# A change to a kernel

A Trainium2 kernel in Tile. Each change is traced through the code before it is run; then its result is given, and at the end why.

## The inputs

From the reference program:

~~~python
D_MODEL = 1024
BATCH = 1
SEQ = 1024
DEPTH = 1
HEAD_DIM = 64
D_ATTN = D_MODEL // 2
D_RWKV = D_MODEL - D_ATTN
D_MIX = D_ATTN + D_RWKV
N_ATTN_HEADS = D_ATTN // HEAD_DIM
N_RWKV_HEADS = D_RWKV // HEAD_DIM
DILATED_BRANCHES = ((128, 1), (512, 4), (2048, 16))
Q_BLOCK = 128
LORA_DECAY = 32
LORA_AAA = 32
LORA_MV = 32
LORA_GATE = 96
D_FF = 4 * D_MODEL
NORM_EPS = 1e-6
GN_EPS = 64e-5
N_SHIFT = 3 * D_RWKV + LORA_DECAY + LORA_AAA + LORA_GATE
N_COLS_FIRST = 3 * D_ATTN + N_SHIFT
N_COLS_REST = N_COLS_FIRST + LORA_MV
kernel_name = "hybrid_dilated_attn_rwkv7_sandwich"
_drawn_inputs = setup_inputs
def setup_inputs(seed: int = 0) -> dict:
    key = jax.random.key(seed)
    ks = iter(jax.random.split(key, 40))
    f32 = jnp.float32
    nrm = lambda shape, scale: jax.random.normal(next(ks), shape, f32) * scale
    gain = lambda shape: 1.0 + nrm(shape, 0.05)
    L1 = DEPTH - 1
    return {
        "x": nrm((BATCH, SEQ, D_MODEL), 1.0),
        "norm_mix_pre": gain((DEPTH, D_MODEL)),
        "norm_mix_post": gain((DEPTH, D_MODEL)),
        "norm_ffn_pre": gain((DEPTH, D_MODEL)),
        "norm_ffn_post": gain((DEPTH, D_MODEL)),
        "w_in_first": nrm((D_MODEL, N_COLS_FIRST), D_MODEL ** -0.5),
        "w_in_rest": nrm((L1, D_MODEL, N_COLS_REST), D_MODEL ** -0.5),
        "mu_shift": jax.random.uniform(next(ks), (DEPTH, N_SHIFT), f32),
        "mu_shift_mv": jax.random.uniform(next(ks), (L1, LORA_MV), f32),
        "attn_out_gain": gain((DEPTH, D_ATTN)),
        "decay_w0": jax.random.uniform(next(ks), (DEPTH, D_RWKV), f32, -5.0, 0.0),
        "decay_up": nrm((DEPTH, LORA_DECAY, D_RWKV), 0.5 * LORA_DECAY ** -0.5),
        "aaa_a0": nrm((DEPTH, D_RWKV), 0.1),
        "aaa_up": nrm((DEPTH, LORA_AAA, D_RWKV), 0.5 * LORA_AAA ** -0.5),
        "mv_v0": nrm((L1, D_RWKV), 0.5),
        "mv_up": nrm((L1, LORA_MV, D_RWKV), 0.5 * LORA_MV ** -0.5),
        "gate_up": nrm((DEPTH, LORA_GATE, D_RWKV), LORA_GATE ** -0.5),
        "k_k": 0.85 + nrm((DEPTH, D_RWKV), 0.1),
        "k_a": 1.0 + nrm((DEPTH, D_RWKV), 0.1),
        "r_k": nrm((DEPTH, N_RWKV_HEADS, HEAD_DIM), 0.1),
        "gn_w": gain((DEPTH, D_RWKV)),
        "gn_b": nrm((DEPTH, D_RWKV), 0.02),
        "w_out": nrm((DEPTH, D_MIX, D_MODEL), D_MIX ** -0.5),
        "w_ffn_up": nrm((DEPTH, D_MODEL, D_FF), D_MODEL ** -0.5),
        "w_ffn_down": nrm((DEPTH, D_FF, D_MODEL), D_FF ** -0.5),
    }
def setup_inputs(seed=0):
    import zlib
    import numpy as np
    out = dict(_drawn_inputs(seed))
    spreads = {}
    factors = {'decay_up': 5.252, 'aaa_a0': 3.836, 'gn_w': 3.302, 'gn_b': 8.0}
    for name, (base, spread) in spreads.items():
        noise = np.random.default_rng([zlib.crc32(name.encode()), seed]).standard_normal(out[name].shape)
        drawn = base * np.exp(spread * noise) if base else spread * noise
        out[name] = __import__('jax').numpy.asarray(drawn.astype(out[name].dtype))
    for name, factor in factors.items():
        out[name] = (out[name] * factor).astype(out[name].dtype)
    return out
~~~

## The kernel

This version passes the check below. Parts that the changes do not touch are left out, as marked.

~~~python
import math
import numpy as np
import concourse.bass as bass
import concourse.tile as tile
from concourse import mybir
F32 = mybir.dt.float32
F32R = mybir.dt.float32r
I32 = mybir.dt.int32
AF = mybir.ActivationFunctionType
OP = mybir.AluOpType
AX = mybir.AxisListType
PSUM = bass.MemoryType.PSUM
DRAM = bass.MemoryType.DRAM
P = 128
S = 1024
D = 1024
KB = D // P
# ... lines 18 to 26 left out
WAIT = {'mrg1.0': 26.0, 'mrg1.3': 4.0, 'mrg2.0': 15.5, 'mrg3.0': 19.5, 'vo3_1': 10.5, 'pre1.0': 9.5, 'e0': 14.5, 'mrg0.0': 29.5, 'vo0_1': 18.5, 'pre3.0': 7.0, 'ab0': 13, 'ab1': 5.0, 'norm3': 3, 'norm2': 3.5, 'vo1_0': 6, 'pre0.0': 6.5, 'vo0_0': 13.0, 'mrg1.2': 5.0, 'vo2_1': 9.5, 'pre2.0': 9.0, 'vo1_1': 6.5, 'vo2_0': 8.0, 'vo3_0': 12.0, 'mrg3.1': 3.5, 'e2': 1, 'c2.2': 1, 'pre1.3': 4, 'T4': 1, 'mrg3.3': 1, 'e4': 1.0, 'VU3': 5.5, 'c3.1': 4.0, 'c6.2': 1.5, 'EO1_1': 1, 'PE4': 5.0, 'e1.0': 2.5, 'e5': 2.5, 'pre2': 0, 'EO0_1': 2, 'e6.0': 0, 'VU7': 1.5, 'ab0.0': 1.5, 'T5': 1, 'e7': 6, 'VU1': 5, 'ab5.0': 4, 'e6': 1.0, 'c4.0': 1, 'EO4_0': 11.0, 'e5.0': 0, 'ab2.0': 2.5, 'c1.1': 2.0, 'e3': 1.5, 'EO5_1': 5, 'VU4': 7.5, 'c1.2': 1, 'ab4': 0, 'e7.0': 2.5, 'EO5_0': 2.5, 'c5.2': 1, 'c2.1': 2.5, 'T1': 5, 'ab3': 0, 'pre1': 0, 'pre2.1': 0, 'mrg2.2': 4, 'c0': 4, 'EO2_1': 3, 'e1': 0}
PRI = (300, 600, 3500, 2500)
# ... lines 29 to 31 left out
def hybrid_kernel(tc, x, par, cst, strip, win, wup_lora, gup, gnwb, grow, wout, wup, wdown, out, dbg=None):
    nc = tc.nc
    PE, V, A, G = nc.tensor, nc.vector, nc.scalar, nc.gpsimd
    dbg = dbg or {}
    def mm(o, lhsT, rhs, start=True, stop=True):
        return PE.matmul(o, lhsT, rhs, start=start, stop=stop, skip_group_check=True)
    def mm3(o, lh, ll, rh, rl, start, stop):
        mm(o, lh, rh, start, False)
        mm(o, ll, rh, False, False)
        mm(o, lh, rl, False, stop)
    with (
        tc.tile_pool(name="const", bufs=1) as cp,
        tc.tile_pool(name="stage", bufs=2) as stg,
        tc.tile_pool(name="small", bufs=2) as sm,
        tc.tile_pool(name="psum", bufs=2, space=PSUM) as ps,
        tc.tile_pool(name="dram", bufs=1, space=DRAM) as dp,
        tc.tile_pool(name="top", bufs=1, side="right") as tp,
    ):
# ... lines 50 to 54 left out
        ident = c[:, CC_ID:CC_ID + 128]
        bone = c[:, CC_BONE:CC_BONE + 2]
        mask = c[:, CC_MASK:CC_MASK + 128].rearrange("p (a t) -> p a t", a=2)
        def rsqrt(y, xin, n, nm, tg=""):
# ... lines 59 to 77 left out
            V.tensor_tensor(m, m, v_, OP.mult)
            V.scalar_tensor_tensor(y, m, 1.5, y, OP.add, OP.mult)
        r_d = dp.tile([S, 512], F32, name="r_d")
        a_d = dp.tile([P, 4, S], F32, name="a_d")
        rd_d = dp.tile([4, 4, 2, 2, P], F32, name="rd_d")
        g_d = dp.tile([S, 512], F32, name="g_d")
        x_d = dp.tile([S, D], F32, name="x_d")
        u_d = [dp.tile([P, 16 * 512], F32, name=f"u_d{i}") for i in range(7)]
        t_d = dp.tile([2, 512, S], F32, name="t_d")
# ... lines 87 to 92 stand in the diff
        z_d = [dp.tile([32, 4160], F32, name=f"z_d{i}") for i in range(2)]
        zp_d = dp.tile([8, 64, 2, 4, 2, 64], F32, name="zp_d")
        left = tc.tile_pool(name="hT", bufs=1)
        hpool = left.__enter__()
# ... lines 97 to 103 stand in the diff
            raw = stg.tile([P, KB, P], F32, name=f"wr_{nm}", tag="wr", bufs=3)
            E.dma_start(raw, src)
            hi = stg.tile([P, KB, P], F32R, name=f"wh_{nm}", tag="wh")
            lo = stg.tile([P, KB, P], F32R, name=f"wl_{nm}", tag="wl")
            A.activation(hi, raw, AF.Copy)
            return raw, hi, lo
        wslab = lambda i: win[i].rearrange("p (k m) -> p k m", k=KB)
        def proj_mm(nm, hf, hi, lo):
            pz = ps.tile([P, 512], F32, name=f"z_{nm}_{hf}", tag="z")
            ts = slice(hf * 512, hf * 512 + 512)
# ... lines 114 to 116 left out
        def proj(nm, blk, evac):
            raw, hi, lo = load_w(wslab(blk), nm)
# ... lines 119 to 126 left out
        with tc.tile_pool(name="xin", bufs=1, side="right") as xp:
# ... lines 128 to 133 left out
            def stat_x(u):
                for t in (2 * u, 2 * u + 1):
                    sq = xp.tile([P, D], mybir.dt.bfloat16, name=f"xsq{t}", tag="sq")
# ... lines 137 to 140 left out
            def turn_x(u):
                tt = slice(u * 256, u * 256 + 256)
                for q in range(4):
                    tag = "wwabcyww"[4 * (u % 2) + q]
                    pt = ps.tile([P, 2, 256], F32, name=f"xT{u}_{q}", tag=tag, bufs=2 if tag == "w" else 1)
# ... lines 146 to 178 left out
            def low2(hf):
                pz = ps.tile([P, 512], F32, name=f"z_L2_{hf}", tag="z")
                ts = slice(hf * 512, hf * 512 + 512)
# ... lines 182 to 225 left out
            th = l0.tile([32, S], F32, name="th")
# ... lines 227 to 255 left out
        def lora():
# ... lines 257 to 269 left out
            for b in range(4):
                for q, T_ in ((0, TW), (1, TA)):
# ... lines 272 to 280 left out
                        tl2 = cm
                    out_.append((t_d[q, b * P:(b + 1) * P, :], tl2))
                    if len(out_) > 1:
                        nc.sync.dma_start(*out_.pop(0))
                    yield 0.5, 1.5
            yield 0.0, 3.0
            nc.sync.dma_start(*out_.pop(0))
        def gate():
            for t in range(8):
# ... lines 290 to 296 stand in the diff
        def d_full(d, h):
            v = d[h * 16:h * 16 + 16]
            return bass.AP(tensor=v.tensor, offset=v.offset, ap=[[64, 64], [4160, 16], [1, 64]])
        def d_blk(d):
            v = d[0:32]
            return bass.AP(tensor=v.tensor, offset=v.offset, ap=[[1040, P], [64, 16], [1, 16]])
        R = {}
        own = (slice(0, 64), slice(64, 128))
        lo, hi = own
# ... lines 306 to 308 left out
        def t5(name, tag, bufs=1):
            return R["p"].tile([P, 512], F32, name=name, tag=tag, bufs=bufs)
        def bank(name, tag, shape=(P, 8, 64), bufs=1):
            return ps.tile(list(shape), F32, name=name, tag=tag, bufs=bufs)
        def norms(p):
            pst = bank(f"pst{p}", "a", (P, 512))
            for f in range(2):
                k_ = KR[4 + p, f]
                sq = t5(f"sq{p}_{f}", "Rt", 2)
# ... lines 318 to 331 left out
        def pre_pair(p):
            col = lambda base: pr[:, base + p:base + p + 1]
            PcL, BON, n2, T = R["PcL"], R["BON"], N2.pop(p), IN.pop(p)
# ... lines 335 to 422 left out
        def merge(p):
            N, zd = Ns.pop(p), z_d[p % 2]
            t16 = lambda nm, tag, bufs=1: R["p"].tile([P, 16, 64], F32, name=f"{nm}{p}", tag=tag, bufs=bufs)
            Z, X, W = t16("Z", "Z"), t16("X", "VU"), t16("W", "Zq", 2)
# ... lines 427 to 530 left out
        def unit_c(n):
            T1, T2 = st.pop(n)
            HV = HVs[n]
            Y = Ys[n] = t5(f"Y{n}", "Y", 2)
            for c_ in range(2):
# ... lines 536 to 545 left out
                VU = VUs[n]
# ... lines 547 to 550 left out
                if n < 7 or c_ == 0:
                    dst = HV[lo, 1] if c_ == 0 else HVs[n + 1][lo, 0]
# ... lines 553 to 556 left out
        def unit_g(n):
            if n == 0:
                R["gwb"] = [R["p"].tile([P, 512], F32, name=f"gw{q}", tag=f"gw{q}") for q in range(2)]
                for q in range(2):
                    nc.sync.dma_start(R["gwb"][q], gnwb[q:q + 1, :].to_broadcast([P, 512]))
            ts = slice(n * P, (n + 1) * P)
# ... lines 563 to 566 left out
            Y = Ys.pop(n)
            ysq = t5(f"ysq{n}", "ysq")
            A.activation(ysq, Y, AF.Square)
            vr = sm.tile([P, 8], F32, name=f"vr{n}", tag="vr")
            rs = sm.tile([P, 8], F32, name=f"rs{n}", tag="rs")
            V.tensor_reduce(vr, c8(ysq), axis=AX.X, op=OP.add)
            V.tensor_scalar(vr, vr, 1.0 / DH, GN_EPS, op0=OP.mult, op1=OP.add)
            rsqrt(rs, vr, 8, f"gn{n}", "g")
            V.tensor_tensor(c8(bv), c8(bv), bc(R["BON"][:, n].rearrange("p q h -> p (q h)"), 64), OP.mult)
            V.tensor_tensor(bv, bv, R["gwb"][1], OP.add)
            V.tensor_tensor(c8(Y), c8(Y), bc(rs, 64), OP.mult)
# ... lines 578 to 585 stand in the diff
            pv = bank(f"pv{p}_{hf}", "y")
            for t in range(4):
                PE.transpose(fl(pv[:, 2 * t:2 * t + 2]), zt_[:, t * P:(t + 1) * P], ident)
# ... lines 589 to 596 stand in the diff
            for d, src in ((v_d, vt), (vc_d, vc)):
                nc.sync.dma_start(d[hf * 512:hf * 512 + 512, p * P:(p + 1) * P].rearrange("(t q) m -> q t m", q=P),
                                  src.rearrange("p (t m) -> p t m", t=4))
            yield 0.0, 2.5
# ... lines 601 to 606 stand in the diff
                        last[0] = sm.tile([P, 1], F32, name=f"car_{nm}", tag="carry")
                    shift_evac(zt_, pz, hf, pr[:, PC_MU + i:PC_MU + i + 1], mu1[:, i:i + 1], last[0])
                else:
                    A.activation(zt_, pz, AF.Copy)
                if i < 8:
                    KR[i, hf] = zt_
# ... lines 613 to 619 stand in the diff
                j = next((j for j, t in enumerate(todo) if t[3] is None or t[3] in done), None)
                if j is None:
                    return None
                u = todo.pop(j)
                raw, hi_, lo_ = load_w(wslab(2 + u[1]), u[0], A)
                for q in (slice(0, 4), slice(4, 8)):
                    V.tensor_tensor(lo_[:, q], raw[:, q], hi_[:, q].bitcast(F32), OP.subtract)
                return u, hi_, lo_
            nxt = None
            while todo or nxt:
                nxt = nxt or pick()
                if not nxt:
                    yield None
                    continue
                (nm, i, shift, _), hi_, lo_ = nxt
                nxt = pick()
                ev = proj_spill(nm, i, shift)
                for hf in range(2):
                    pz = ps.tile([P, 512], F32, name=f"z_{nm}_{hf}", tag="z")
                    ts = slice(hf * 512, hf * 512 + 512)
                    for k in range(KB):
                        mm3(pz, hi_[:, k, :], lo_[:, k, :], hT[:, 0, k, ts], hT[:, 1, k, ts], k == 0, k == KB - 1)
# ... lines 642 to 651 stand in the diff
                    if all(x[0] in done for x in map(pre, j[2])):
                        jobs.remove(j)
                        live.append([max([done[x] + d for x, d in map(pre, j[2])] + [0.0]) + WAIT.get(j[0], j[3]), j, None, 0, ()])
                live.sort(key=lambda e: order[e[1][0]])
                for e in live:
                    if e[0] <= now and all(x in done and done[x] + d <= now for x, d in e[4]):
                        if e[2] is None:
                            e[2] = e[1][1]()
                        with tc.high_priority(offset=e[1][4]):
                            got = next(e[2], None)
                        if got is None:
                            done[e[1][0]] = now
                            live.remove(e)
                        else:
                            now += got[0]
                            e[0] = now + WAIT.get(f"{e[1][0]}.{e[3]}", got[1])
                            e[3] += 1
                            if len(got) > 2 and got[2]:
                                done[got[2]] = now
# ... lines 671 to 684 stand in the diff
            R["ctx"] = tc.tile_pool(name="rwkv", bufs=1, side="right")
            R["p"] = R["ctx"].__enter__()
            R["PcL"] = R["p"].tile([64, 16, 4, 2], F32, name="PcL")
            R["BON"] = R["p"].tile([P, 8, 4, 2], F32, name="BON")
            yield 0.0, 0.0
        def open_tr():
            R["TR"] = [trp.tile([P, 2, 4, 2, 2, 64], F32, name=f"TR{i}", tag=f"TR{i}") for i in range(2)]
            for i in range(2):
                G.memset(R["TR"][i][hi].rearrange("p c q h s m -> p (c q h) s m")[:, :, 1, :], 0.0)
            yield 0.0, 0.0
        todo = [(f"{n}{p}", 4 * j + p, True, need if p > 1 else None) for p in range(4)
# ... lines 696 to 699 left out
        jobs = [("lora", lora, [], 8.0, 0), ("open", open_units, ["lora"], 0.0, 0)]
# ... lines 701 to 711 left out
        jobs.append(("tr", open_tr, ["gate"], 0.0, 0))
        vos = [f"vo{p}_{hf}" for p in range(4) for hf in range(2)]
        for n in range(8):
            jobs.append((f"ld{n + 4}", lambda n=n: unit_ld(n), {0: ["pre3", "tr"], 1: ["P0"], 2: ["mrg3"], 3: ["P1"]}.get(n, [f"P{n - 2}"]), 0.0 if n else 3.0, PRI[1]))
            jobs.append((f"zl{n}", lambda n=n: unit_zl(n), [f"e{n - 2}"] if n > 1 else ["mrg3"], 0.0 if n > 1 else 3.0, PRI[1]))
            jobs.append((f"hv{n}", lambda n=n: unit_hv(n), vos + ([f"C{n - 2}"] if n > 1 else ["pre3"]), 1.0, PRI[2]))
            jobs.append((f"vu{n}", lambda n=n: unit_vu(n), vos + ([f"C{n - 2}"] if n > 1 else ["mrg3"]), 1.0, PRI[2]))
            jobs.append((f"ab{n}", lambda n=n: unit_ab(n, st), [f"ld{n + 4}"] + ([f"C{n - 2}"] if n > 1 else []), 0.0, PRI[1]))
            jobs.append((f"e{n}", lambda n=n: unit_e(n, st), [(f"h{n}", 1.0), f"zl{n}"] + ([f"e{n - 1}"] if n else []), 0.0, PRI[1]))
# ... lines 721 to 729 stand in the diff
        w2_ctx = tc.tile_pool(name="w2", bufs=4, side="right")
        w2p = w2_ctx.__enter__()
        at_ctx = tc.tile_pool(name="attn", bufs=2, side="right")
# ... lines 733 to 820 stand in the diff
            nc.sync.dma_start(raw, wout[k * P:(k + 1) * P, :])
            w = WO[k] = pool.tile([P, 2, D], F32R, name=f"WO{k}", tag=tag, bufs=4)
            if k < 4:
                ga = pr[:, PC_GATT + k:PC_GATT + k + 1]
                A.activation(w[:, 0], raw, AF.Copy, scale=ga)
                V.scalar_tensor_tensor(w[:, 1], raw, ga, w[:, 0].bitcast(F32), OP.mult, OP.subtract)
# ... lines 827 to 861 stand in the diff
            mx = stg.tile([P, 2, 4, P], F32R, name=f"mxr{t}", tag="wh")
            A.activation(mx[:, 0], pt, AF.Copy)
            V.tensor_tensor(mx[:, 1], pt, mx[:, 0].bitcast(F32), OP.subtract)
            return mx
        def half_a(t):
            m = mp.tile([P, 4, P], F32, name=f"ma{t}", tag="ma")
            nc.sync.dma_start(m, a_d[:, :, (t ^ 1) * P:(t ^ 1) * P + P])
            mx = stg.tile([P, 2, 4, P], F32R, name=f"mxa{t}", tag="wl")
            A.activation(mx[:, 0], m, AF.Copy)
            V.tensor_tensor(mx[:, 1], m, mx[:, 0].bitcast(F32), OP.subtract)
            return mx
        def half_mm(t, pm, mx, k0, first, last):
            for n in range(2):
                ns = slice(n * 512, n * 512 + 512)
                for k in range(4):
                    w = WO[k0 + k]
                    mm3(pm[n], mx[:, 0, k], mx[:, 1, k], w[:, 0, ns], w[:, 1, ns], first and k == 0, last and k == 3)
        def mix_x1(t, pm, y=None):
            tt = slice(t * P, (t + 1) * P)
            xt = stg.tile([P, D], F32, name=f"xr{t}", tag="wr", bufs=3)
            nc.sync.dma_start(xt, x[tt, :])
            st = sm.tile([P, 8], F32, name=f"st{t}", tag="st", bufs=4)
# ... lines 884 to 890 stand in the diff
                for n in range(2):
                    V.scalar_tensor_tensor(src[n], pm[n], sa[:, 1, t:t + 1], src[n], OP.mult, OP.add)
            for n in range(2):
                A.activation(jm, src[n], AF.Square, accum_out=st[:, 2 + n:3 + n])
            V.tensor_tensor(st[:, 2:3], st[:, 2:3], st[:, 3:4], OP.add)
            if joint:
                V.tensor_tensor(st[:, 2:3], st[:, 2:3], sa[:, 3, t:t + 1], OP.mult)
            rstd1(st[:, 4:5], st[:, 2:3], f"m{t}")
            if joint:
                V.tensor_tensor(st[:, 4:5], st[:, 4:5], sa[:, 1, t:t + 1], OP.mult)
            for n in range(2):
                ns = slice(n * 512, n * 512 + 512)
# ... lines 903 to 912 left out
        def mix_h2(t, yg, between=None):
            h = t // 4
            qs = slice((t % 4) * P, (t % 4 + 1) * P)
            f = lambda z: z[:, :, qs]
            pt = []
            for q in range(2):
                pt.append(ps.tile([P, 4, P], F32, name=f"h2t{t}_{q}", tag="cy"[q], bufs=1))
# ... lines 920 to 923 left out
            if h == 0:
                for q in range(2):
                    last = V.tensor_tensor(HB[q, 0][:, 1, :, qs], pt[q], HB[q, 0].bitcast(F32)[:, 0, :, qs], OP.subtract)
                return last
            B11, B21 = HB[0, 0].bitcast(F32), HB[1, 0].bitcast(F32)
            V.tensor_tensor(f(T1), pt[0], B11[:, 0, :, qs], OP.subtract)
            V.tensor_tensor(f(T1), f(T1), B11[:, 1, :, qs], OP.subtract)
            V.tensor_tensor(f(T2), pt[1], f(T1), OP.subtract)
            if between:
                between()
            V.tensor_tensor(HB[1, 1][:, 1, :, qs], pt[1], HB[1, 1].bitcast(F32)[:, 0, :, qs], OP.subtract)
            V.tensor_tensor(f(T3), f(T2), B11[:, 0, :, qs], OP.subtract)
            V.tensor_tensor(f(T3), f(T3), B11[:, 1, :, qs], OP.subtract)
            V.tensor_tensor(f(T4), B21[:, 0, :, qs], f(T2), OP.subtract)
# ... lines 938 to 952 stand in the diff
        V.tensor_reduce(sa[:, 0, :], pq, axis=AX.X, op=OP.add)
        V.tensor_scalar(sa[:, 0, :], sa[:, 0, :], 1.0 / 512, NORM_EPS, op0=OP.mult, op1=OP.add)
        rsqrt(sa[:, 1, :], sa[:, 0, :], 8, "a", "wa")
        V.tensor_tensor(sa[:, 2, :], sa[:, 0, :], sa[:, 1, :], OP.mult)
        V.tensor_tensor(sa[:, 3, :], sa[:, 1, :], sa[:, 1, :], OP.mult)
        at_ctx.__exit__(None, None, None)
        if "A" in dbg:
            nc.sync.dma_start(dbg["A"], a_d)
        h2_ctx = tc.tile_pool(name="h2", bufs=1, side="right")
        h2p = h2_ctx.__enter__()
        HB = {(q, h): h2p.tile([P, 2, 4, 512], F32R, name=f"HB{q}{h}") for q, h in ((0, 0), (1, 0), (1, 1))}
        T2, T1, T3, T4 = (h2p.tile([P, 4, 512], F32, name=f"T{k}", tag="T", bufs=5) for k in (2, 1, 3, 4))
        ygs = {}
        ax = {0: half_a(ORD[0])}
        pms[0] = pm_new(ORD[0], "ww")
        pms[1] = pm_new(ORD[1], "bc")
        pe_order = tc.manual_schedule(engines={mybir.EngineType.PE})
# ... lines 970 to 987 left out
        def bank(nm, tag):
            return ps.tile([P, 512], F32, name=nm, tag=tag, bufs=2 if tag in "zw" else 1)
        def split_w(raw, nm, E=V, pool=None):
            w = (pool or w2p).tile([P, 2, D], F32R, name=f"wo{nm}", tag="w2" if pool is None else "wx", bufs=4 if pool is None else 3)
# ... lines 992 to 995 left out
        def up_raw(cb, nm):
            raw = stg.tile([P, D], F32, name=f"wr_up{nm}", tag="wr", bufs=3)
# ... lines 998 to 1000 left out
            s21 = stg.tile([P, D], F32, name=f"s21_{j}", tag="wh")
# ... lines 1002 to 1028 left out
        TS = {k: [t] for k, t in ((2, T2), (1, T1), (3, T3), (4, T4))}
        early_, late = slice(0, 384), slice(384, 512)
        for k, v in TS.items():
            v.append(tp.tile([P, 4, 512], F32R, name=f"T{k}h", tag="woA", bufs=4))
            A.activation(v[1][:, :, early_], v[0][:, :, early_], AF.Copy)
        def t_low(k, qs, E):
            raw, hi, lo = TS[k]
            E.tensor_tensor(lo[:, :, qs], raw[:, :, qs], hi.bitcast(F32)[:, :, qs], OP.subtract)
        new_low = lambda k: TS[k].append(h2p.tile([P, 4, 512], F32R, name=f"T{k}l", tag="T", bufs=5))
# ... lines 1038 to 1041 left out
        raw = up_raw(4, "e2")
        W1[2] = [stg.tile([P, D], F32R, name=f"w12{q}", tag=("wh", "wl")[q]) for q in range(2)]
        A.activation(W1[2][0], raw, AF.Copy)
        V.tensor_tensor(W1[2][1], raw, W1[2][0].bitcast(F32), OP.subtract)
        def t2_late():
            A.activation(TS[2][1][:, :, late], T2[:, :, late], AF.Copy)
            t_low(2, late, V)
        mix_h2(ORD[7], ygs.pop(7), t2_late)
        up_first(2, W1[2])
        for k in (1, 3, 4):
            A.activation(TS[k][1][:, :, late], TS[k][0][:, :, late], AF.Copy)
            new_low(k)
# ... lines 1054 to 1059 stand in the diff
            def evac(nm, src, add=None):
                u = fp.tile([P, 512], F32, name=f"u{nm}", tag="uq", bufs=8)
                r = fp.tile([P, 512], F32, name=f"r{nm}", tag="r", bufs=2)
                if add is not None:
                    V.tensor_tensor(u, src, add, OP.add)
                    src = u
                A.activation(r, src, AF.Relu)
                V.scalar_tensor_tensor(u, src, 0.0, r, OP.max, OP.mult)
                return u
            def keep(nm, src):
# ... lines 1070 to 1077 left out
            def up_last(j, ws, c11):
                X = XB[j]
                s2, s1, s3, s4, a22 = ws
                prod(X, s2, HT[2], False)
                Z = bank(f"Z{j}", ZT[j % 2])
# ... lines 1083 to 1092 left out
                S = [fp.tile([P, 512], F32, name=f"S{k}_{j}", tag="uq", bufs=8) for k in (1, 2, 3, 4)]
# ... lines 1094 to 1122 left out
        with tc.tile_pool(name="ffd", bufs=1) as fp:
# ... lines 1124 to 1161 left out
                ur = stg.tile([P, D], F32, name=f"ur{i}_{g}", tag="wr", bufs=3)
# ... lines 1163 to 1276 left out
def kernel(**inputs):
# ... lines 1278 to 1282 left out
    for name in _INS:
        a = np.ascontiguousarray(t[name])
        arrays[f"in_{name}_dram"] = a
        args.append(nc.dram_tensor(f"in_{name}_dram", a.shape, mybir.dt.from_np(a.dtype), kind="ExternalInput").ap())
    args.append(nc.dram_tensor("out_0_dram", (S, D), F32, kind="ExternalOutput").ap())
# ... lines 1288 to 1291 left out
~~~

## The check

Each version is built for the chip and then run in the instruction-level simulator with its race detector on. The run must end, and the outputs must be finite and agree with the reference within bounds. A version can fail by a data race, a semaphore race, a deadlock, NaN or inf, wrong values, a read of memory that it has not written, or a refusal by the build. The simulator fills memory that was never written with NaN and refuses most reads of bytes that still belong to an earlier tile. Tile gives a tile its slot at its first write; tiles of one tag take their slots in the order in which the code first writes them, while other ready work may be reordered; a deadlock over slots is found when the kernel is built.

## Change 1, to the kernel above

~~~diff
--- before.py
+++ after.py
@@ -87,6 +87,7 @@
         zs_d = dp.tile([24, P, S], F32, name="zs_d")
         ar_d = dp.tile([8, P, 2, 4, P], F32, name="ar_d")
         bk_d = dp.tile([8, P, 2, 4, P], F32, name="bk_d")
+        qk_d = dp.tile([8, 2, P, S], F32R, name="qk_d")
         v_d = dp.tile([S, 512], F32, name="v_d")
         vc_d = dp.tile([S, 512], F32, name="vc_d")
         n_d = [dp.tile([32, 4160], F32, name=f"n_d{i}") for i in range(2)]
@@ -97,7 +98,7 @@
         hT = hpool.tile([P, 2, KB, S], F32R, name="hT", tag="big")
         ev_ctx = tc.tile_pool(name="ev", bufs=2)
         evp = ev_ctx.__enter__()
-        evb = [3]
+        evb = [4]
         def gcopy(dst, src):
             G.tensor_scalar(dst, src, 1.0, 0.0, op0=OP.mult, op1=OP.add)
         def load_w(src, nm, E=nc.sync):
@@ -290,7 +291,7 @@
                 pg = ps.tile([P, 512], F32, name=f"g{t}", tag="w")
                 tt = slice(t * P, (t + 1) * P)
                 mm3(pg, sgh[:, tt], sgl[:, tt], gh, gl, True, True)
-                go = evp.tile([P, 512], F32, name=f"go{t}", tag="ev", bufs=3)
+                go = evp.tile([P, 512], F32, name=f"go{t}", tag="ev", bufs=4)
                 A.activation(go, pg, AF.Copy)
                 nc.scalar.dma_start(g_d[t * P:(t + 1) * P, :], go)
                 yield 0.7, 0.7
@@ -578,8 +579,9 @@
             V.tensor_tensor(Y, Y, R["gwb"][0], OP.mult)
             V.tensor_tensor(Y, Y, bv, OP.add)
             V.tensor_tensor(Y, Y, gg, OP.mult)
-            yield 0.0, 11.0
-            nc.sync.dma_start(r_d[ts, :], Y)
+            if n < 6:
+                yield 0.0, 11.0
+            (nc.sync if n < 6 else A).dma_start(r_d[ts, :], Y)
             yield 0.0, 0.0
         def v_out(p, hf):
             zt_ = VZ.pop((p, hf))
@@ -589,8 +591,8 @@
             mv = sm.tile([P, 8], F32, name=f"mv{p}_{hf}", tag="mv")
             V.tensor_reduce(mv, pv, axis=AX.X, op=OP.add)
             V.tensor_scalar(mv, mv, 1.0 / DH, None, op0=OP.mult)
-            vt = evp.tile([P, 512], F32, name=f"vt{p}_{hf}", tag="ev", bufs=3)
-            vc = evp.tile([P, 512], F32, name=f"vc{p}_{hf}", tag="ev", bufs=3)
+            vt = evp.tile([P, 512], F32, name=f"vt{p}_{hf}", tag="ev", bufs=4)
+            vc = evp.tile([P, 512], F32, name=f"vc{p}_{hf}", tag="ev", bufs=4)
             A.activation(c8(vt), pv, AF.Copy)
             V.tensor_tensor(c8(vc), pv, bc(mv, 64), OP.subtract)
             yield 0.5, 3.0
@@ -601,6 +603,15 @@
         def proj_spill(nm, i, shift):
             last = [None]
             def ev(hf, pz):
+                hs_ = slice(hf * 512, hf * 512 + 512)
+                if 12 <= i < 20:
+                    sc = -0.125 if i < 16 else 1.0
+                    zh, zl_ = (evp.tile([P, 512], F32R, name=f"ev{c_}_{nm}_{hf}", tag="ev", bufs=evb[0]) for c_ in "hl")
+                    A.activation(zh, pz, AF.Copy, scale=sc)
+                    V.scalar_tensor_tensor(zl_, pz, sc, zh.bitcast(F32), OP.mult, OP.subtract)
+                    for j, t in enumerate((zh, zl_)):
+                        A.dma_start(qk_d[i - 12, j, :, hs_], t)
+                    return
                 zt_ = evp.tile([P, 512], F32, name=f"ev_{nm}_{hf}", tag="ev" if i >= 8 else "kr", bufs=evb[0] if i >= 8 else 8)
                 if shift:
                     if hf == 0:
@@ -613,7 +624,7 @@
                 elif i < 12:
                     VZ[i - 8, hf] = zt_
                 else:
-                    A.dma_start(zs_d[i, :, hf * 512:hf * 512 + 512], zt_)
+                    A.dma_start(zs_d[i, :, hs_], zt_)
             return ev
         def slabs(todo, done):
             def pick():
@@ -642,10 +653,10 @@
                         if k == KB - 1:
                             ev(hf, pz)
                         yield 0.7, [f"{nm}_{hf}", nm][:1 + hf] if k == KB - 1 else []
-        def drive(todo, jobs):
-            now, done, live = 0.0, {}, []
+        def drive(jobs, z, done):
+            now, live = 0.0, []
             pre = lambda x: x if isinstance(x, tuple) else (x, 0.0)
-            z = slabs(todo, done)
+            order = {j[0]: i for i, j in enumerate(jobs)}
             jobs = list(jobs)
             while jobs or live:
                 for j in list(jobs):
@@ -671,14 +682,15 @@
                             e[4] = got[3] if len(got) > 3 else ()
                         break
                 else:
-                    step = next(z, None)
-                    if step is None:
+                    step = next(z, "end")
+                    if step == "end" and "z" not in done:
+                        done["z"] = now
+                    elif step in ("end", None):
                         now = min(max([e[0]] + [done[x] + d for x, d in e[4]]) for e in live if all(x in done for x, d in e[4]))
                     else:
                         now += step[0]
                         for nm in step[1]:
                             done[nm] = now
-            return z
         def open_units():
             lp_ctx.__exit__(None, None, None)
             l0_ctx.__exit__(None, None, None)
@@ -721,9 +733,11 @@
             jobs.append((f"c{n}", lambda n=n: unit_c(n), [(f"ab{n}", WAIT.get(f"T{n}", 5.0)), "mrg3", (f"hv{n}", 4.0)] + ([(f"C{n - 1}", WAIT.get(f"H{n}", 1.8))] if n else [])
                          + ([f"g{n - 2}"] if n > 1 else []), 0.0, PRI[2]))
             jobs.append((f"g{n}", lambda n=n: unit_g(n), [f"g{n - 1}", f"c{n - 1}"] if n else ["mrg3"], 0.0, 0))
-        order = {j[0]: i for i, j in enumerate(jobs)}
-        with tc.manual_schedule(engines={mybir.EngineType.PE, mybir.EngineType.SP}):
-            rest = drive(todo, jobs)
+        pe_order = tc.manual_schedule(engines={mybir.EngineType.PE, mybir.EngineType.SP})
+        pe_order.__enter__()
+        done = {}
+        rest = slabs(todo, done)
+        drive(jobs, rest, done)
         R["ctx"].__exit__(None, None, None)
         tr_ctx.__exit__(None, None, None)
         ev_ctx.__exit__(None, None, None)
@@ -733,88 +747,115 @@
         ap_ = evp = at_ctx.__enter__()
         evb[0] = 2
         sa = cp.tile([P, 9, 8], F32, name="sa")[:, 0:4]
-        stripT = ap_.tile([P, S], F32, name="stripT", bufs=1)
-        sqa = ap_.tile([P, S], F32, name="sqa", bufs=1)
-        nc.sync.dma_start(stripT, strip)
-        last_av = [None]
-        def attn_pair(p):
-            Q, K_ = [], []
-            for src, T_, sc in ((12, Q, -0.125), (16, K_, 1.0)):
-                raw = stg.tile([P, S], F32, name=f"{'qk'[src > 12]}r{p}", tag="wr", bufs=3)
-                nc.sync.dma_start(raw, zs_d[src + p])
-                th, tl = (ap_.tile([P, S], F32R, name=f"{'qk'[src > 12]}{c_}{p}", tag=f"{'qk'[src > 12]}{c_}") for c_ in "hl")
-                A.activation(th, raw, AF.Copy, scale=sc)
-                V.scalar_tensor_tensor(tl, raw, sc, th.bitcast(F32), OP.mult, OP.subtract)
-                T_ += [th, tl]
+        aset = {q: ap_ for q in (0, 2)}
+        at, sx, ptt, pot = {}, {}, {}, {}
+        def at_load(p):
+            at[p] = []
+            for h in range(2):
+                t3 = [aset[p].tile([P, S], F32R, name=f"{nm}{p}_{h}", tag=f"{nm}{h}", bufs=1) for nm in ("qs", "kh", "kl")]
+                at[p].append(t3)
+                hs_ = slice(64 * h, 64 * h + 64)
+                for d in range(2):
+                    nc.sync.dma_start(t3[0][own[d]], qk_d[p, d, hs_, :])
+                for j in range(2):
+                    for d in range(2):
+                        nc.sync.dma_start(t3[1 + j][own[d]], qk_d[4 + p, j, hs_, :])
+            if p == 0:
+                nc.sync.dma_start(stripT, strip)
+            yield 0.0, 0.0
+        def at_vt(p):
             vT = stg.tile([P, S], F32, name=f"vT{p}", tag="wr", bufs=3)
             nc.sync.dma_start(vT, zs_d[20 + p])
-            Vt = ap_.tile([P, 8, P], F32, name=f"Vt{p}", tag="Vt", bufs=1)
+            yield 0.0, 4.5
+            Vt = ap_.tile([P, 8, P], F32, name=f"Vt{p}", tag="Vt", bufs=2)
+            at[p, "v"] = Vt
             for q in range(2):
-                pt = ps.tile([P, 4, P], F32, name=f"vt{p}_{q}", tag="yb"[q], bufs=1)
+                pt = ps.tile([P, 4, P], F32, name=f"vt{p}_{q}", tag="z")
                 for t in range(4):
                     PE.transpose(pt[:, t], vT[:, (4 * q + t) * P:(4 * q + t + 1) * P], ident)
                 A.activation(Vt[:, 4 * q:4 * q + 4, :], pt, AF.Copy)
-            def av(g, PTs, rb):
-                po = ps.tile([P, 512], F32, name=f"po{p}_{g}", tag="by"[g % 2], bufs=1)[:, 0:256]
-                for j in [0, 2 * g + 1] + list(range(1, 2 * g + 1)):
-                    n = 128 if j > 2 * g else 256
-                    for h in range(2):
-                        last_av[0] = mm(po[own[h], 0:n], Vt[:, j, h * 64:h * 64 + 64], PTs[h][:, 256 * j:256 * j + n], j == 0, j == 2 * g or g == 0)
-                cols = slice(256 * g, 256 * g + 256)
-                ao = ap_.tile([P, 512], F32, name=f"ao{p}_{g}", tag="ev")[:, 0:256]
-                V.tensor_tensor(ao, po, rb, OP.mult)
-                nc.sync.dma_start(a_d[:, p, cols], ao)
-                if p == 0:
-                    A.activation(sqa[:, cols], ao, AF.Square)
+                yield 0.45, 0.0
+        def at_s(p, i):
+            w, n = P * (i + 1), 8 * p + i
+            nbk = 1 if w <= 512 else 2
+            sx[n] = [ap_.tile([P, S], F32, name=f"S{p}_{i}_{h}", tag="S", bufs=4) for h in range(2)]
+            mn = [sm.tile([P, 2], F32, name=f"mn{p}_{i}_{h}", tag="mn", bufs=4) for h in range(2)]
+            if i % 2 == 0:
+                at[p, "den"] = sm.tile([P, 8, 2], F32, name=f"den{p}_{i // 2}", tag="den")[:, 0:2]
+            den = at[p, "den"]
+            for k in range(nbk):
+                lo_, hi_ = 512 * k, min(w, 512 * k + 512)
+                so = S - w + lo_
+                for h in range(2):
+                    qs, kh, kl = at[p][h]
+                    pS = ps.tile([P, 512], F32, name=f"pS{p}_{i}_{h}_{k}", tag="w")
+                    for q, kk_ in enumerate((kh, kl)):
+                        mm(pS[:, :hi_ - lo_], qs[:, i * P:(i + 1) * P], kk_[:, lo_:hi_], q == 0, q == 1)
+                    V.tensor_tensor_reduce(sx[n][h][:, lo_:hi_], pS[:, :hi_ - lo_], stripT[:, so:so + hi_ - lo_], 1.0,
+                                           3e38 if k == 0 else mn[h][:, 0:1], OP.add, OP.min, accum_out=mn[h][:, k:k + 1])
+                if k < nbk - 1:
+                    yield 0.92, 1.5
+            for h in range(2):
+                A.activation(sx[n][h][:, :w], sx[n][h][:, :w], AF.Exp, scale=-1.0, bias=mn[h][:, nbk - 1:nbk],
+                             accum_out=den[:, h, 1 - i % 2:2 - i % 2])
+            yield 4 * 0.00045 * (hi_ - lo_), 0.0
+        def at_t(p, i):
+            w, n, g = P * (i + 1), 8 * p + i, i // 2
+            nbk = 1 if w <= 512 else 2
+            if i % 2 == 0:
+                ptt[p, g] = [ap_.tile([P, 1920 if g % 2 else 1408], F32, name=f"PT{p}_{g}_{h}", tag=f"PT{g % 2}") for h in range(2)]
+            o = P * (2 * g + 1 - i)
+            for h in range(2):
+                PT = ptt[p, g][h]
+                for k in range(nbk):
+                    nb_ = min(4, i + 1 - 4 * k)
+                    bk_ = k if nbk == 2 else h
+                    pt = ps.tile([P, 4, P], F32, name=f"pT{p}_{i}_{h}_{k}", tag="ac"[bk_], bufs=1)
+                    for j in range(nb_):
+                        PE.transpose(pt[:, j], sx[n][h][:, (4 * k + j) * P:(4 * k + j + 1) * P], ident)
+                    f = (4 * k + nb_ - 1) * 256 + o
+                    dst = PT[:, 4 * k * 256 + o:f + P] if nb_ == 1 else PT.rearrange("p (j c) -> p j c", c=P)[:, (4 * k * 256 + o) // P:f // P + 1:2]
+                    if bk_ == 0:
+                        A.activation(dst, pt[:, 0:nb_], AF.Copy)
+                    else:
+                        V.tensor_copy(dst, pt[:, 0:nb_])
+                if h == 0:
+                    yield 0.105 * (i + 1), max(0.5 + 0.00088 * w, 1.5 if nbk == 2 else 0.0) - 0.105 * (i + 1)
                 else:
-                    sq = ap_.tile([P, 256], F32, name=f"sqa{p}_{g}", tag="sq", bufs=1)
-                    A.activation(sq, ao, AF.Square)
-                    V.tensor_tensor(sqa[:, cols], sqa[:, cols], sq, OP.add)
-            pend = []
-            for g in range(4):
-                PTs = [ap_.tile([P, 1920 if g % 2 else 1408], F32, name=f"PT{p}_{g}_{h}", tag=f"PT{g % 2}") for h in range(2)]
-                den = sm.tile([P, 8, 2], F32, name=f"den{p}_{g}", tag="den")[:, 0:2]
-                for i in (2 * g, 2 * g + 1):
-                    w = P * (i + 1)
-                    nbk = 1 if w <= 512 else 2
-                    Sx = [ap_.tile([P, 512 * nbk], F32, name=f"S{p}_{i}_{h}", tag=f"S{nbk}") for h in range(2)]
-                    mn = [sm.tile([P, 2], F32, name=f"mn{p}_{i}_{h}", tag="mn", bufs=4) for h in range(2)]
-                    for k in range(nbk):
-                        lo_, hi_ = 512 * k, min(w, 512 * k + 512)
-                        so = S - w + lo_
-                        pS = [ps.tile([P, 512], F32, name=f"pS{p}_{i}_{h}_{k}", tag="w") for h in range(2)]
-                        for q, (a_, b_) in enumerate(((1, 0), (0, 0), (0, 1))):
-                            for h in range(2):
-                                mm(pS[h][:, :hi_ - lo_], Q[a_][own[h], i * P:(i + 1) * P], K_[b_][own[h], lo_:hi_], q == 0, q == 2)
-                        for h in range(2):
-                            V.tensor_tensor_reduce(Sx[h][:, lo_:hi_], pS[h][:, :hi_ - lo_], stripT[:, so:so + hi_ - lo_], 1.0,
-                                                   3e38 if k == 0 else mn[h][:, 0:1], OP.add, OP.min,
-                                                   accum_out=mn[h][:, k:k + 1])
-                    for h in range(2):
-                        A.activation(Sx[h][:, :w], Sx[h][:, :w], AF.Exp, scale=-1.0, bias=mn[h][:, nbk - 1:nbk],
-                                     accum_out=den[:, h, 1 - i % 2:2 - i % 2])
-                        o = P * (2 * g + 1 - i)
-                        for k in range(nbk):
-                            nb_ = min(4, i + 1 - 4 * k)
-                            pt = ps.tile([P, 4, P], F32, name=f"pT{p}_{i}_{h}_{k}", tag="ac"[k], bufs=1)
-                            for j in range(nb_):
-                                PE.transpose(pt[:, j], Sx[h][:, (4 * k + j) * P:(4 * k + j + 1) * P], ident)
-                            f = (4 * k + nb_ - 1) * 256 + o
-                            dst = PTs[h][:, 4 * k * 256 + o:f + P] if nb_ == 1 else PTs[h].rearrange("p (j c) -> p j c", c=P)[:, (4 * k * 256 + o) // P:f // P + 1:2]
-                            if k == 0 and (h == 0 or nbk == 2):
-                                A.activation(dst, pt[:, 0:nb_], AF.Copy)
-                            else:
-                                V.tensor_copy(dst, pt[:, 0:nb_])
-                    if i % 2 == 0 and pend:
-                        av(*pend.pop(0))
-                rden = sm.tile([P, 8, 2], F32, name=f"rden{p}_{g}", tag="rden")[:, 0:2]
-                V.reciprocal(rden, den)
-                nc.sync.dma_start(rd_d[p, g].rearrange("h s q -> q h s"), rden)
-                rb = ap_.tile([P, 256], F32, name=f"rb{p}_{g}", tag="rb", bufs=1)
+                    yield 0.105 * (i + 1), 0.0
+            del sx[n]
+        def at_r(p, g):
+            rden = sm.tile([P, 8, 2], F32, name=f"rden{p}_{g}", tag="rden")[:, 0:2]
+            V.reciprocal(rden, at[p, "den"])
+            nc.sync.dma_start(rd_d[p, g].rearrange("h s q -> q h s"), rden)
+            yield 0.0, 3.0, None, ((f"V{4 * p + g - 1}", 0.0),) if p or g else ()
+            rb = at[p, "rb", g] = ap_.tile([P, 256], F32, name=f"rb{p}_{g}", tag="rb", bufs=1)
+            for h in range(2):
+                nc.sync.dma_start(rb[own[h]], rd_d[p, g, h:h + 1].rearrange("o s q -> o (s q)").to_broadcast([64, 256]))
+            yield 0.0, 0.0
+        def at_v(p, g):
+            Vt, PTs = at[p, "v"], ptt.pop((p, g))
+            po = ps.tile([P, 512], F32, name=f"po{p}_{g}", tag="by"[g % 2], bufs=1)[:, 0:256]
+            js = [0, 2 * g + 1] + list(range(1, 2 * g + 1))
+            for x, j in enumerate(js):
+                n = 128 if j > 2 * g else 256
                 for h in range(2):
-                    nc.sync.dma_start(rb[own[h]], rd_d[p, g, h:h + 1].rearrange("o s q -> o (s q)").to_broadcast([64, 256]))
-                pend.append((g, PTs, rb))
-            av(*pend.pop(0))
+                    mm(po[own[h], 0:n], Vt[:, j, h * 64:h * 64 + 64], PTs[h][:, 256 * j:256 * j + n], j == 0, j == 2 * g or g == 0)
+                if x == 4 and g == 3:
+                    yield 2.1, 0.0
+            yield 0.47 * (2 * g + 1) + 0.25 - (2.1 if g == 3 else 0.0), 0.6, f"v{4 * p + g}", ((f"R{4 * p + g}", 3.5),)
+            cols = slice(256 * g, 256 * g + 256)
+            ao = ap_.tile([P, 512], F32, name=f"ao{p}_{g}", tag="ev")[:, 0:256]
+            V.tensor_tensor(ao, po, at.pop((p, "rb", g)), OP.mult)
+            if p == 0:
+                A.activation(sqa[:, cols], ao, AF.Square)
+            else:
+                sq = ap_.tile([P, 256], F32, name=f"sqa{p}_{g}", tag="sq", bufs=1)
+                A.activation(sq, ao, AF.Square)
+                V.tensor_tensor(sqa[:, cols], sqa[:, cols], sq, OP.add)
+            yield 0.0, 1.0
+            nc.sync.dma_start(a_d[:, p, cols], ao)
+            yield 0.0, 0.0
         WO = {}
         def load_wo(k, pool, tag):
             raw = stg.tile([P, D], F32, name=f"wo{k}", tag="wr", bufs=3)
@@ -827,35 +868,86 @@
             else:
                 A.activation(w[:, 0], raw, AF.Copy)
                 V.tensor_tensor(w[:, 1], raw, w[:, 0].bitcast(F32), OP.subtract)
-        for p in range(3):
-            with tc.high_priority(offset=PRI[3]):
-                attn_pair(p)
-            if p == 0:
-                for _ in rest:
-                    pass
-            else:
-                load_wo(2 + 2 * p, w2p, "w2")
-                load_wo(3 + 2 * p, w2p, "w2")
-        left.__exit__(None, None, None)
+        def wo_job(k):
+            load_wo(k, w2p if k > 3 else M["tp"], "w2" if k > 3 else "woA")
+            yield 0.0, 0.0
+        ORD = [0, 4, 1, 5, 2, 6, 3, 7]
+        M, part = {}, {}
+        def open_left():
+            left.__exit__(None, None, None)
+            for nm, bufs in (("tcomb", 1), ("mixy", 2), ("attn1", 1)):
+                M[nm] = tc.tile_pool(name=nm, bufs=bufs)
+                M[nm + "_p"] = M[nm].__enter__()
+            M["tp"], M["yp"] = M["tcomb_p"], M["mixy_p"]
+            aset[1] = aset[3] = M["attn1_p"]
+            yield 0.0, 0.0
+        def r_ahead(i):
+            t = ORD[i]
+            m = w2p.tile([P, 512], F32, name=f"mr{t}", tag="mr", bufs=1)
+            nc.sync.dma_start(m, r_d[t * P:(t + 1) * P, :])
+            yield 0.0, 4.5
+            pt = ps.tile([P, 4, P], F32, name=f"mxtr{t}", tag="z")
+            for j in range(4):
+                PE.transpose(pt[:, j], m[:, j * P:(j + 1) * P], ident)
+            mx = stg.tile([P, 2, 4, P], F32R, name=f"mxr{t}", tag="wh")
+            A.activation(mx[:, 0], pt, AF.Copy)
+            V.tensor_tensor(mx[:, 1], pt, mx[:, 0].bitcast(F32), OP.subtract)
+            yield 0.45, 2.5
+            y = part[i] = M["yp"].tile([P, D], F32, name=f"y{t}", tag="y")
+            for n in range(2):
+                ns = slice(n * 512, n * 512 + 512)
+                pm = ps.tile([P, 512], F32, name=f"pm{t}_{n}", tag="z")
+                for k in range(4):
+                    w = WO[4 + k]
+                    mm3(pm, mx[:, 0, k], mx[:, 1, k], w[:, 0, ns], w[:, 1, ns], k == 0, k == 3)
+                    if k % 2 == 1:
+                        if k == 3:
+                            A.activation(y[:, ns], pm, AF.Copy)
+                        yield 1.36, 0.0
+        jobs = [("L0", lambda: at_load(0), [], 0.0, PRI[3])]
+        for n in range(32):
+            p, i = n // 8, n % 8
+            w = P * (i + 1)
+            jobs.append((f"S{n}", lambda p=p, i=i: at_s(p, i), [(f"L{p}", WAIT.get(f"L{p}", 6.0) if i == 0 else 0.0)] + ([(f"S{n - 1}", WAIT.get(f"w{n}", 1.7))] if n else [])
+                         + ([f"T{n - 2}"] if n > 1 else []), 0.0, PRI[3]))
+        jobs.append(("left", open_left, ["z"], 0.0, PRI[3]))
+        for n in range(32):
+            p, i, g = n // 8, n % 8, n % 8 // 2
+            w = P * (i + 1)
+            G = n // 2
+            jobs.append((f"T{n}", lambda p=p, i=i: at_t(p, i), [(f"S{n}", WAIT.get(f"X{n}", 1.9 + 0.00088 * w))] + ([(f"T{n - 1}", WAIT.get(f"t{n}", 0.8))] if n else [])
+                         + ([f"v{G - 2}"] if G > 1 else []), 0.0, PRI[3]))
+            if i % 2 == 1:
+                jobs.append((f"R{G}", lambda p=p, g=g: at_r(p, g), [(f"S{n}", 3.6 + 0.0018 * w)], 0.0, PRI[3]))
+                jobs.append((f"V{G}", lambda p=p, g=g: at_v(p, g), [(f"T{n}", WAIT.get(f"V{G}", 1.3)), f"VT{p}"] + ([f"V{G - 2}"] if G > 1 else []), 0.0, PRI[3]))
+            if i == 0:
+                jobs.append((f"VT{p}", lambda p=p: at_vt(p), [f"S{max(n - 3, 0)}"] + ([f"v{4 * p - 5}"] if p > 1 else []), 0.0, PRI[3]))
+            if i == 0 and p:
+                jobs.append((f"L{p}", lambda p=p: at_load(p), ["left"] if p == 1 else [f"S{n - 9}"], 0.0, PRI[3]))
+            if n in (8, 10, 12, 14, 20, 22, 24, 26):
+                k = 4 + (n - 8) // 2 if n < 16 else (n - 20) // 2
+                jobs.append((f"wo{k}", lambda k=k: wo_job(k), [f"S{n}"] + (["left"] if k < 4 else []), 0.0, 0))
+        for i in range(2):
+            jobs.append((f"ra{i}", lambda i=i: r_ahead(i), [("wo7", 6.0), ["S18", "ra0"][i]], 0.0, 0))
+        stripT = ap_.tile([P, S], F32, name="stripT", bufs=1)
+        sqa = ap_.tile([P, S], F32, name="sqa", bufs=1)
+        drive(jobs, rest, {})
+        pe_order.__exit__(None, None, None)
+        M["attn1"].__exit__(None, None, None)
         if "R" in dbg:
             nc.sync.dma_start(dbg["R"], r_d)
-        tp_ctx = tc.tile_pool(name="tcomb", bufs=1)
-        tp = tp_ctx.__enter__()
+        tp, tp_ctx = M["tp"], M["tcomb"]
         mix_ctx = tc.tile_pool(name="mix", bufs=2)
         mp = mix_ctx.__enter__()
-        for k in range(4):
-            load_wo(k, tp, "woA")
         gpM = mp.tile([P, D], F32, name="gpM", bufs=1)
         nc.sync.dma_start(gpM, grow[1:2, :].to_broadcast([P, D]))
         gF = mp.tile([P, D], F32, name="gF", bufs=1)
         nc.sync.dma_start(gF, grow[2:3, :].to_broadcast([P, D]))
         BF = mybir.dt.bfloat16
-        ORD = [0, 4, 1, 5, 2, 6, 3, 7]
-        def half_r(t, tag, scaled=True):
+        def half_r(t, tag):
             m = w2p.tile([P, 512], F32, name=f"mr{t}", tag="mr", bufs=1)
             nc.sync.dma_start(m, r_d[t * P:(t + 1) * P, :])
-            if scaled:
-                A.activation(m, m, AF.Copy, scale=sa[:, 2, t:t + 1])
+            A.activation(m, m, AF.Copy, scale=sa[:, 2, t:t + 1])
             pt = ps.tile([P, 4, P], F32, name=f"mxtr{t}", tag=tag, bufs=2 if tag in "zw" else 1)
             for j in range(4):
                 PE.transpose(pt[:, j], m[:, j * P:(j + 1) * P], ident)
@@ -884,7 +976,7 @@
             jm = mp.tile([P, D], BF, name=f"jm{t}", tag="jh", bufs=1)[:, 0:512]
             joint = y is None
             if joint:
-                y = mp.tile([P, D], F32, name=f"y{t}", tag="y")
+                y = M["yp"].tile([P, D], F32, name=f"y{t}", tag="y")
                 src = pm
             else:
                 src = [y[:, n * 512:n * 512 + 512] for n in range(2)]
@@ -938,15 +1030,7 @@
             V.tensor_tensor(f(T4), B21[:, 1, :, qs], f(T4), OP.add)
         def pm_new(t, tags):
             return [ps.tile([P, 512], F32, name=f"pm{t}_{n}", tag=tags[n], bufs=2 if tags[n] in "zw" else 1) for n in range(2)]
-        with tc.high_priority(offset=PRI[3]):
-            attn_pair(3)
-        rx, part, pms = {0: half_r(ORD[0], "z", False), 1: half_r(ORD[1], "z", False)}, {}, {}
-        for i in range(2):
-            pr_ = pm_new(ORD[i], "zz")
-            half_mm(ORD[i], pr_, rx.pop(i), 4, True, True)
-            part[i] = mp.tile([P, D], F32, name=f"y{ORD[i]}", tag="y")
-            for n in range(2):
-                A.activation(part[i][:, n * 512:n * 512 + 512], pr_[n], AF.Copy)
+        rx, pms = {}, {}
         pq = ps.tile([P, 8, 2], F32, name="pq", tag="a", bufs=1)
         for t in range(8):
             mm(pq[:, t ^ 1], sqa[:, t * P:(t + 1) * P], bone)
@@ -1054,6 +1138,7 @@
             t_low(k, slice(0, 512), V)
         HT = {k: v[1:] for k, v in TS.items()}
         mix_ctx.__exit__(None, None, None)
+        M["mixy"].__exit__(None, None, None)
         if "x1" in dbg:
             nc.sync.dma_start(dbg["x1"], x_d)
         with tc.tile_pool(name="ffn", bufs=1) as fp:
~~~

### Trace

1. Hunks in order.
 - `qk_d`: new DRAM tile `[8,2,P,S]` in F32R.
 - `evb` 3→4, and the tag "ev" `bufs` 3→4 in `gate` and `v_out`.
 - `unit_g`: for n≥6, no delay, and the `r_d` store goes on the ACT queue.
 - `proj_spill`: slabs 12..19 are split to F32R `zh`, `zl_` and stored in `qk_d`.
 - `drive`: takes the generator and `done`, and marks "z".
 - PE/SP manual schedule held open over both drives.
 - Attention rewritten as jobs `at_load`, `at_vt`, `at_s`, `at_t`, `at_r`, `at_v`, with tags qs/kh/kl, S, PT0/1, den, rb, ev and PSUM w, a, c, b, y, z.
 - Output weights and `r_ahead` become jobs; pools tcomb, mixy, attn1 open inside a job.
 - A loop assigns `G = n // 2`.
 - `half_r` loses `scaled`; `y` moves to `M["yp"]`; mixy is closed after mix.

2. Ring "ev", first drive. Each producer fills its tile and then stores it. With `evb = [4]` and `bufs=4` in all three places the depth is consistent. One q/k evacuation takes two slots, `zh` and `zl_`; both are written and sent before `return`, so no slot is held for a later trace point. In the second drive `evb[0] = 2` and `evp` is the attention pool, whose depth is 2, the same as `ao`. This closes.

3. `unit_g` store. For n=7, `Y` is read by `A.dma_start(r_d[ts, :], Y)`. Later `r_ahead` reads rows of `r_d` for t=0 and t=4 through `nc.sync.dma_start(m, r_d[...])`. Does a queue change lose the order? Tile tracks the DRAM tile's accesses and generates the semaphores, so a read of the same rows waits for the store's completion.

4. Scheduler termination. In the second drive `done` is `{}`, while `slabs` keeps the old dictionary for `t[3] in done`. The first drive ran until `jobs or live` was empty, so any job named there is in the old one. When the generator ends, `step == "end" and "z" not in done` sets "z"; "left" needs "z", L1 needs "left", and S8 needs L1. Before that, S0..S7 need only L0, S and T. First trip: L0, S0, T0 and S1. Middle: R5 waits after its first yield for V4; V4 waits for R4, which waits for V3, and the chain falls to R0 with `()`. Last: V15 needs T31, VT3, V13 and R15. No cycle appears.

5. Slot order in attention.
 - "S" has 4 slots, two tiles per n; S_n lists `T{n - 2}`, whose transposes have by then been traced.
 - PT0/PT1 hold two tiles each; T lists `v{G - 2}`, marked only after the matmuls that read them.
 - `rb` has one slot; R's second half waits for the preceding V.
 - `den` has two. R0's reciprocal becomes eligible 4.06 after S1. S2 takes at least 1.7+0.69 and T2 another 2.24, so T2 starts at 4.63 or later, and S4, which opens the third `den`, needs T2. R0 is earlier in the job order, so it goes first.
 - Banks: w 2, z 2, a, b, c, y make 8. An open slab holds one z bank while `at_vt` fills and evacuates the other within a step.

6. PT shape, g=3, i=7: o = 0, k=1, nb_=4, so f = 7·256 = 1792, ending at 1920, the tile's width. For g=2, i=5, f = 1280 and the end is 1408. Both fit. In `at_s`, `qs` stacks q high on partitions 0-63 and q low on 64-127, while `kh` and `kl` each repeat on both halves; the two matmuls sum all four products.

7. Pools. `left` exits only after "z", when the slabs' last reads of `hT` are traced. Then tcomb, mixy and attn1 open; attn1 exits, mix opens, mix exits and mixy exits. That is stack order.

8. `G = n // 2` stands in the body of `hybrid_kernel`, where `G` was `nc.gpsimd`. Who uses `G` afterwards? `open_tr` has `G.memset`, but it ran in the first drive. `gcopy` uses `G.tensor_scalar`, and no printed line calls it. The printed later calls `t_low(2, late, V)` and `t_low(k, slice(0, 512), V)` pass V. A left-out use of `G` would break on an integer; no printed line does, so this stays open as a risk.

9. Operands of the new DMAs. The stores are
 `A.dma_start(qk_d[i - 12, j, :, hs_], t)`
 where `t` is `zh` or `zl_`, F32R in SBUF, and `qk_d` is F32R in DRAM. The loads are
 `nc.sync.dma_start(t3[0][own[d]], qk_d[p, d, hs_, :])`
 and the same into `t3[1 + j]`, all F32R. The queues are ACT and SP, both HWDGE. Is this a plain copy because the names on both sides match? The Trainium skill's DMA page (DMA: Bandwidth & Descriptors) says otherwise: a float32r source is taken as float32, so a destination of float32r is always a cast. A cast in DMA belongs to the GpSimd queue only, and the page says this split is enforced at build time.

10. Does a view undo it? In the compute lines `zh.bitcast(F32)` appears, but the DMA takes `t`, the uncast tile, and `qk_d[...]` is sliced with no bitcast. The loads' destinations are likewise bare slices. The other printed DMAs go to F32 tiles: `raw` in `load_w`, `m` in `half_a`, `vT` from `zs_d`; the F32R copies of `raw` and `m` are made afterwards by compute instructions. So the change introduces the first printed F32R destination, on 16 stores per k-index pair of halves (8 slabs × 2 halves × 2 parts = 32 in all) and on 6 loads per head.

11. Which is met first? If a q/k slab is traced in the first drive, its `A.dma_start` into `qk_d` is refused there; otherwise L0 or the first q/k slab is refused in the second drive. Either precedes the possible `G` failure in the mix or FFN part. Neither depends on a schedule.

12. Weighing. Slot order, banks, job graph and shapes hold on the printed lines. The F32R DMAs on HWDGE queues conflict with a stated build-time rule on every schedule, and the rebinding of `G` adds a possible second refusal. The forecast is that the build refuses the kernel at a DMA whose destination is float32r.

Verdict before the run: the build refuses it (chance of passing: 24 in 100).

### Result

The version was refused by the build.

~~~text
ValueError: only gpsimd can initiate dmas that cast (dtypes that differ, or float32r to float32r), but attempted to cast in_=AP(tensor=Tile(name='evh_aq0_0_2544', shape=VecI64([128, 512]), dtype=dt.float32r, base_partition=0, manual_sbuf_range=None, manual_base_name=None, donated_from=None), offset=0, ap=[[512, 128], [1, 512]], const_val=None, runtime_checks=(), dep_tracking_offset=None) to out=AP(tensor=Tile(name='qk_d_96', shape=VecI64([8, 2, 128, 1024]), dtype=dt.float32r, base_partition=0, manual_sbuf_range=None, manual_base_name=None, donated_from=None), offset=0, ap=[[1024, 128], [1, 512]], const_val=None, runtime_checks=(), dep_tracking_offset=None)
  line 740, in hybrid_kernel: drive(jobs, rest, done)
  line 685, in drive: step = next(z, "end")
  line 654, in slabs: ev(hf, pz)
  line 613, in ev: A.dma_start(qk_d[i - 12, j, :, hs_], t)
~~~

## Trying a fix

Step 9 found it. The message's `in_`, `evh_aq0_0_2544`, is `zh` of slab `aq0`, and its `out`, `qk_d_96`, is the DRAM tile; both are float32r, and the line is `A.dma_start(qk_d[i - 12, j, :, hs_], t)`. The SP loads in `at_load` share the slip.

~~~diff
--- before.py
+++ after.py
@@ -88,5 +88,5 @@
         ar_d = dp.tile([8, P, 2, 4, P], F32, name="ar_d")
         bk_d = dp.tile([8, P, 2, 4, P], F32, name="bk_d")
-        qk_d = dp.tile([8, 2, P, S], F32R, name="qk_d")
+        qk_d = dp.tile([8, 2, P, S], F32, name="qk_d")
         v_d = dp.tile([S, 512], F32, name="v_d")
         vc_d = dp.tile([S, 512], F32, name="vc_d")
@@ -611,5 +611,5 @@
                     V.scalar_tensor_tensor(zl_, pz, sc, zh.bitcast(F32), OP.mult, OP.subtract)
                     for j, t in enumerate((zh, zl_)):
-                        A.dma_start(qk_d[i - 12, j, :, hs_], t)
+                        A.dma_start(qk_d[i - 12, j, :, hs_], t.bitcast(F32))
                     return
                 zt_ = evp.tile([P, 512], F32, name=f"ev_{nm}_{hf}", tag="ev" if i >= 8 else "kr", bufs=evb[0] if i >= 8 else 8)
@@ -757,8 +757,8 @@
                 hs_ = slice(64 * h, 64 * h + 64)
                 for d in range(2):
-                    nc.sync.dma_start(t3[0][own[d]], qk_d[p, d, hs_, :])
+                    nc.gpsimd.dma_start(t3[0][own[d]], qk_d[p, d, hs_, :])
                 for j in range(2):
                     for d in range(2):
-                        nc.sync.dma_start(t3[1 + j][own[d]], qk_d[4 + p, j, hs_, :])
+                        nc.gpsimd.dma_start(t3[1 + j][own[d]], qk_d[4 + p, j, hs_, :])
             if p == 0:
                 nc.sync.dma_start(stripT, strip)
@@ -915,10 +915,10 @@
             p, i, g = n // 8, n % 8, n % 8 // 2
             w = P * (i + 1)
-            G = n // 2
+            grp_ = n // 2
             jobs.append((f"T{n}", lambda p=p, i=i: at_t(p, i), [(f"S{n}", WAIT.get(f"X{n}", 1.9 + 0.00088 * w))] + ([(f"T{n - 1}", WAIT.get(f"t{n}", 0.8))] if n else [])
-                         + ([f"v{G - 2}"] if G > 1 else []), 0.0, PRI[3]))
+                         + ([f"v{grp_ - 2}"] if grp_ > 1 else []), 0.0, PRI[3]))
             if i % 2 == 1:
-                jobs.append((f"R{G}", lambda p=p, g=g: at_r(p, g), [(f"S{n}", 3.6 + 0.0018 * w)], 0.0, PRI[3]))
-                jobs.append((f"V{G}", lambda p=p, g=g: at_v(p, g), [(f"T{n}", WAIT.get(f"V{G}", 1.3)), f"VT{p}"] + ([f"V{G - 2}"] if G > 1 else []), 0.0, PRI[3]))
+                jobs.append((f"R{grp_}", lambda p=p, g=g: at_r(p, g), [(f"S{n}", 3.6 + 0.0018 * w)], 0.0, PRI[3]))
+                jobs.append((f"V{grp_}", lambda p=p, g=g: at_v(p, g), [(f"T{n}", WAIT.get(f"V{grp_}", 1.3)), f"VT{p}"] + ([f"V{grp_ - 2}"] if grp_ > 1 else []), 0.0, PRI[3]))
             if i == 0:
                 jobs.append((f"VT{p}", lambda p=p: at_vt(p), [f"S{max(n - 3, 0)}"] + ([f"v{4 * p - 5}"] if p > 1 else []), 0.0, PRI[3]))
~~~

The stores become float32 to float32 and carry the same bits. The loads, which must write float32r tiles for the matmuls, move to GpSimd, where a cast is allowed. The renamed loop variable keeps `G` as the engine, closing the risk of step 8. Pool is outside the manual schedule, so the loads may be placed differently. Slot order and the space for the pools opened inside `open_left` are the faults that the first one may have hidden. Chance of passing: 69 in 100.

The patched version read memory that it had not written, or went out of bounds.

~~~text
RuntimeError: Attempt to read data for sbuf tensor den0_1_5127 (id: 505) accessed memory that's partially uninitialized
~~~

### A second try, on top of the first

The run shows that the cast fault is gone: the build now passes, and a fault that it hid appears. The message names `den0_1_5127`, the sum tile that `at_s(0, 2)` opens for group 1, as partially uninitialized when read. `at_s` stores each such tile under `at[p, "den"]`, with no group, and `at_r` looks the key up only when it runs. R0 becomes eligible 3.6 + 0.0018 · 256 = 4.06 after S1, whereas S2 asks by default for only 1.7. S2 thus likely runs first, replaces group 0's tile by `den0_1` and fills one of its two last-index columns, since i=2 writes 1:2. S3 has yet to write 0:1 when R0's `V.reciprocal` reads both. The change's shared key set this off. A repair has to bind each reader to its own group, as `at[p, "rb", g]` does; delaying S2 would depend on timing.

~~~diff
--- before.py
+++ after.py
@@ -782,6 +782,6 @@
             mn = [sm.tile([P, 2], F32, name=f"mn{p}_{i}_{h}", tag="mn", bufs=4) for h in range(2)]
             if i % 2 == 0:
-                at[p, "den"] = sm.tile([P, 8, 2], F32, name=f"den{p}_{i // 2}", tag="den")[:, 0:2]
-            den = at[p, "den"]
+                at[p, "den", i // 2] = sm.tile([P, 8, 2], F32, name=f"den{p}_{i // 2}", tag="den")[:, 0:2]
+            den = at[p, "den", i // 2]
             for k in range(nbk):
                 lo_, hi_ = 512 * k, min(w, 512 * k + 512)
@@ -827,5 +827,5 @@
         def at_r(p, g):
             rden = sm.tile([P, 8, 2], F32, name=f"rden{p}_{g}", tag="rden")[:, 0:2]
-            V.reciprocal(rden, at[p, "den"])
+            V.reciprocal(rden, at.pop((p, "den", g)))
             nc.sync.dma_start(rd_d[p, g].rearrange("h s q -> q h s"), rden)
             yield 0.0, 3.0, None, ((f"V{4 * p + g - 1}", 0.0),) if p or g else ()
~~~

Each reciprocal now reads the tile that both row blocks of its own group have filled, because R lists the odd S, which follows the even one. The key is dropped only there, after its last writer. With two `den` slots the third tile must not be needed before the first reciprocal; step 5's margin is narrow, but the reciprocal depends on no later group. Values and slots past this read remain untested, which is the larger risk. Chance of passing: 77 in 100.

The patched version passed the check.

The pass confirms that reader and writers of `den` now share a group key, so the patch cures that fault, and the two patches together cure both for the check; it was not run on a chip. The loads give up the SP queue and its manual order; a `bitcast(F32)` on their destinations would take away the cast too. The second try says that a repair has to bind each reader to its own group. That is too strict: a dependency that makes S2 wait for R0, and so on for each later group, would also keep the old key safe without resting on times, though no run tries it. The renaming of `G` was never run alone and is not proven needed.

## Why change 1 failed

The deciding rule is on the Trainium skill's page on DMA bandwidth and descriptors: a float32r source is read as float32, so a float32r destination always casts, and casting is for GpSimd only. Before the change, q and k went to DRAM and back as F32, and compute instructions made the F32R pair after the load, so no printed DMA had a float32r destination.

The second fault falls under another rule: a job that looks up a shared entry when it runs gets whatever was bound last, so an entry that a later group may rebind needs the group in its key, or a dependency that puts its readers before the rebinding. Before the change, `den` was a local variable of the loop over g, and its reciprocal stood in the same pass, after both row blocks.

The patches cure both faults for the check: the store is a plain F32 copy, the load a cast on the queue that allows it, and each reciprocal has its own group's sums.

On a chip. The build refuses this version, so no program exists and nothing reaches a chip.

The trace in hindsight. The forecast of a refusal was right. Steps 9 and 10 decided it, from the skill page's cast rule and the missing bitcast.

Missed in step 5: on its times R0 does go before S4, but S2 can go before R0 and rebind the key `at[p, "den"]`. The job graph has no edge against this, so step 12's statement that it holds is false. The build stopped first; the first try's run, past the build, then showed this second fault.

Step 2's "Each producer fills its tile and then stores it" is false for the v slabs: `VZ[i - 8, hf] = zt_` keeps an "ev" tile until `v_out` transposes it, so its slot is held to a later trace point. No run failed by this.

Step 11, "either precedes": the message settles the branch, the slab in the first drive.

Step 10's "16 stores per k-index pair of halves" is wrong; 8 slabs × 2 halves × 2 parts is 32 in all.

Step 8's `G` doubt rested on left-out lines. The patched version renames the variable, and no run shows whether that was needed.

To carry over. When a change makes a DMA's destination float32r on the ACT or SP queue, expect a refusal even where the source is float32r too: by the message, a DMA casts where the dtypes differ, or from float32r to float32r. Float32 as both source and destination, or a GpSimd queue, keeps to the rule. When it splits a loop into jobs, check that each key of a shared dictionary names everything that its entry varies with, or that a dependency puts every reader before the rebinding.
